# A change to a kernel

A Trainium2 kernel in raw Bass. Each change is traced through the code before it is run; then its result is given, and at the end why.

## The inputs

From the reference program:

~~~python
D_MODEL = 1024
BATCH = 1
SEQ = 256
DEPTH = 2
N_A_LAYERS = max(1, DEPTH // 2)
N_B_LAYERS = DEPTH - N_A_LAYERS
D_RNN = 1536
N_RNN_BLOCKS = 16
RNN_BLOCK = D_RNN // N_RNN_BLOCKS
CONV_WIDTH = 4
RGLRU_C = 8.0
D_FF = -(-8 * D_MODEL // (3 * 256)) * 256
N_HEADS = 16
N_KV_GROUPS = 4
HEADS_PER_GROUP = N_HEADS // N_KV_GROUPS
D_QK = 96
D_V = 64
ROPE_DIMS = D_QK // 4
ROPE_THETA = 500000.0
CMP_BLOCK = 32
CMP_STRIDE = 16
CMP_HIDDEN = 256
SEL_BLOCK = 64
SEL_TOPK = 8
WINDOW = 512
Q_BLOCK = 128
N_BRANCH = 3
EPS = 1e-6
N_MIXERS = 2
N_A = (DEPTH + 1) // N_MIXERS
N_B = DEPTH // N_MIXERS
S5_WIDTH = D_MODEL
S5_GROUP = 16
S5_GROUPS = S5_WIDTH // S5_GROUP
S5_STATE = 64
S5_CHUNK = 128
S5_DT_MIN = 1e-3
S5_DT_MAX = 1e-1
N_HEADS_2 = 8
HEAD_DIM = D_MODEL // N_HEADS_2
ATTN_WIDTH = N_HEADS_2 * HEAD_DIM
MOBA_BLOCK = 256
MOBA_TOPK = 3
ROT_DIM = HEAD_DIM // 4
D_FF_2 = 2816
MACARON_WEIGHT = 0.5
_drawn_inputs = setup_inputs
def setup_inputs(seed=0):
    out = dict(first_inputs(seed))
    for name, value in second_inputs(seed + 1).items():
        if name != "x":
            out[name + "_2"] = value
    return out
def setup_inputs(seed=0):
    import zlib
    import numpy as np
    out = dict(_drawn_inputs(seed))
    spreads = {}
    factors = {'norm_g': 3.683,
     'a_conv_b': 3.6,
     'a_b_ra': 8.0,
     'a_b_ix': 8.0,
     'kv_norm_g': 8.0,
     'cmp_pos_k': 8.0,
     'cmp_pos_v': 3.093,
     'b_gate_bias': 8.0,
     'ffn_norm_2': 3.506,
     'mix_norm_2': 5.904,
     's5_a_re_2': 8.0,
     's5_b_re_2': 2.892,
     's5_b_im_2': 2.913,
     's5_c_re_2': 2.963,
     's5_c_im_2': 2.906,
     'moba_q_norm_2': 8.0,
     'moba_k_norm_2': 8.0}
    for name, (base, spread) in spreads.items():
        noise = np.random.default_rng([zlib.crc32(name.encode()), seed]).standard_normal(out[name].shape)
        drawn = base * np.exp(spread * noise) if base else spread * noise
        out[name] = __import__('jax').numpy.asarray(drawn.astype(out[name].dtype))
    for name, factor in factors.items():
        out[name] = (out[name] * factor).astype(out[name].dtype)
    return out
~~~

## The kernel

This version passes the check below. Parts that the changes do not touch are left out, as marked.

~~~python
from contextlib import ExitStack
import numpy as np
import concourse.bass as bass
import concourse.mybir as mybir
ALU = mybir.AluOpType
ACT = mybir.ActivationFunctionType
AX = mybir.AxisListType
F32 = mybir.dt.float32
F32R = mybir.dt.float32r
I32 = mybir.dt.int32
P = 128
T = 256
# ... lines 13 to 19 left out
GT = 3
# ... lines 21 to 30 left out
SPLIT = 4
# ... lines 32 to 34 left out
NG = 4
CB = 32
CS = 16
NC = (T - CB) // CS + 1
NA_CMASK = 3 * T + P
NA_TAB = NA_CMASK + 2 * NC
MO_TAB = 3 * T + P
NA_V_BANKS = ((5, 6), (7, 3))
# ... lines 43 to 50 left out
NA_SMALL = NA_GATE + 48
ST = 32
CH = 64
# ... lines 54 to 76 left out
HALF = {"w8": 8 * P, "w22": 11 * P, "w12": 6 * P}
# ... lines 78 to 89 left out
        dict(kind="ffn", gain="ffn_11", scale=0.5),
    ]
# ... lines 92 to 98 stand in the diff
def number_phases(phases):
    units, at = [], {k: 0 for k in HALF}
    hg = extra = 0
    for n, ph in enumerate(phases):
        ph["u0"] = len(units)
# ... lines 104 to 116 left out
    for ph in phases:
# ... lines 118 to 120 left out
def two_blocks(nc, ins, out, phases):
    units = number_phases(phases)
    n_halves = 2 * len(units)
    with ExitStack() as ctx:
        def sem(name):
            return ctx.enter_context(nc.semaphore(name))
        base = (nc.sbuf_base + 31) // 32 * 32
        place = [base]
        def sb(name, shape, dt=F32, at=None):
            size = int(np.prod(shape[1:])) * 4
            size = (size + 31) // 32 * 32
            if at is None:
                at = place[0]
                place[0] += size
                assert place[0] <= nc.sbuf_usable_end, (name, place[0])
            return nc.alloc_sbuf_tensor_at(name, list(shape), dt, offset=at)
        class Region:
            def __init__(self, start, end):
                self.at, self.end = start, end
            def sb(self, name, shape, dt=F32):
                size = (int(np.prod(shape[1:])) * 4 + 31) // 32 * 32
                t = sb(name, shape, dt, at=self.at)
                self.at += size
                assert self.at <= self.end, (name, self.at - self.end)
                return t
# ... lines 146 to 169 left out
        region = (place[0], nc.sbuf_usable_end // 32 * 32)
# ... lines 171 to 178 left out
        bank = [nc.alloc_psum_tensor(f"bank{b}", [P, 512], F32) for b in range(8)]
# ... lines 180 to 183 left out
        half_used = sem("half_used")
# ... lines 185 to 211 left out
        for ph in phases:
# ... lines 213 to 223 left out
        def phase_of(kind):
            return next((ph for ph in phases if ph["kind"] == kind), None)
# ... lines 226 to 259 left out
        def rec_f(g):
            slot = GT * (g % 2)
            return xb[:, slot:slot + GT, 0:T]
        na = Region(*region)
        hq = na.sb("hq", [P, 2, KT, T], F32R)
# ... lines 265 to 288 stand in the diff
        na_tab = na.sb("na_tab", [P, NA_TAB])
        na_small = na.sb("na_small", [P, NA_SMALL])
        kc_s = na.sb("kc_s", [P, NG * 32])
        sc_rows = [[prob[2][:, i, :] for i in range(2)], [raw[i][:, HALF["w8"] * 2:HALF["w8"] * 2 + T] for i in range(2)]]
        hk_s = na.sb("hk_s", [P, 2, NG * NC])
# ... lines 294 to 317 left out
        tabs_in = sem("tabs_in")
        hqhi_made = sem("hqhi_made")
        hq_made = sem("hq_made")
# ... lines 321 to 328 stand in the diff
        logits_scaled = sem("logits_scaled")
        gate_turned = sem("gate_turned")
        cmp_done = sem("cmp_done")
# ... lines 332 to 337 stand in the diff
        turned = sem("turned")
# ... lines 339 to 368 left out
        for ph in phases:
# ... lines 370 to 374 left out
        class Attention:
# ... lines 376 to 387 left out
            def step(self, n):
# ... lines 389 to 409 left out
        for ph in phases:
# ... lines 411 to 512 left out
        def _(sp):
            def load(unit, it=0, row_step=0):
                kind, row = units[unit]
                size = 2 * HALF[kind]
                if unit >= RAW:
                    sp.wait_ge(lo_made, 2 * (unit - RAW) + 2 + 2 * row_step * it)
                src = ins[kind]
                if unit == 0:
                    half = size // 2
                    sp.dma_start(raw[0][:, 0:half], src[row, :, 0:half]).then_inc(first_half_in, 16)
                    sp.wait_ge(x_in[0], 16)
                    sp.dma_start(raw[0][:, half:size], src[row, :, half:size]).then_inc(raw_loaded[0], 16)
                    sp.wait_ge(x_in[1], 16)
                    return
                if row_step:
                    src = src[bass.ds(row + row_step * it, 1)].rearrange("a p n -> p (a n)")
                else:
# ... lines 530 to 539 stand in the diff
                if run >= 2 * BODY:
                    trips = run // BODY
                    with sp.Fori(0, trips) as it:
                        for j in range(BODY):
                            load(unit + j, it, BODY)
                    unit += BODY * trips
                else:
                    for j in range(run):
                        load(unit + j)
                    unit += run
                    if unit == RAW and phase_of("rglru"):
                        sp.dma_start(gate_w[:, :, :], ins["gate_w"]).then_inc(gate_w_in, 16)
        @block.gpsimd
        def _(pool):
# ... lines 554 to 629 left out
            def rglru_phase(ph):
                for g in range(4):
                    slot = GT * (g % 2)
# ... lines 633 to 648 left out
            class Turns:
# ... lines 650 to 662 left out
                def rotate(self, src, dst, at, landed):
# ... lines 664 to 671 left out
                    pool.tensor_tensor(self.turn[0:n2, :, :], src[0:n2, :, :], cos, ALU.mult).then_inc(turn_step, 1)
                    pool.wait_ge(turn_step, 2 * n + 2)
                    pool.tensor_tensor(dst[0:n2, :, :], self.turn[0:n2, :, :], buf[0:n2, :, :], ALU.add).then_inc(turned, 1)
                def run(self, items):
                    base = self.n_turns
                    at = [None] * len(items)
                    for i, (src, _, ready) in enumerate(items):
                        pool.wait_ge(*ready)
                        at[i] = self.swap(src, (turned, base + i - 1) if base + i >= 2 else None)
# ... lines 681 to 683 left out
            def nsa_phase(ph):
# ... lines 685 to 696 stand in the diff
                pool.memset(score_c[:, :, :, :], 0.0).then_inc(pads_zero, 1)
                turns = Turns("nsa", na_tab, 12, swap_s, turn_s)
# ... lines 699 to 705 stand in the diff
                    return q_s[:, 2 * v:2 * v + 2, :]
# ... lines 707 to 709 left out
                def join_queries(i):
                    pool.wait_ge(proj_read, base + 13 + 3 * i)
                    for p in range(3):
                        pool.dma_start(q_s[32 * p:32 * p + 32, 12 + 2 * i:14 + 2 * i, :],
                                       q_s[96:P, 6 * i + p:6 * i + p + 4:3, :]).then_inc(joined[2 + i], 16)
# ... lines 715 to 739 left out
            def own(instruction):
                small[0] += 1
                instruction.then_inc(pool_step, 1)
                pool.wait_ge(pool_step, small[0])
# ... lines 744 to 804 left out
        def _(act):
# ... lines 806 to 852 left out
            def project(ph, half0, per_tile):
                for m in range(KT):
                    for j in range(per_tile):
                        split_hi(half0 + m * per_tile + j + SPLIT)
                    if ph["tables"] and m == 5:
                        s5_table()
                    after_tile(ph, m)
# ... lines 860 to 953 left out
            def attention(att, at_step, behind_exps={}):
                def exps(n):
                    job, branch, group, b, keys = att.step(n)
# ... lines 957 to 966 left out
                def keep(n):
                    job, branch, group, b, keys = att.step(n)
# ... lines 969 to 994 left out
            def nsa_phase(ph):
# ... lines 996 to 1004 stand in the diff
                    else:
                        act.wait_ge(joined[2 + u - 6], 48)
                    act.activation(qr_s[0:96, 2 * u:2 * u + 2, :], q_s[0:96, 2 * u:2 * u + 2, :], ACT.Copy).then_inc(q_copied, 1)
                def rows_of_scores(part):
                    act.wait_ge(sc_rows_done, part + 1)
                    for i in range(2):
                        act.activation(sc_rows[part][i], bank[4][:, T * i:T * i + T], ACT.Copy).then_inc(sc_rows_kept, 1)
                def compressed_exps(part):
                    act.wait_ge(sc_ready, part + 1)
                    x = score_c[:, :, 8 * part:8 * part + 8, 0:NC]
                    act.activation(x, x, ACT.Exp).then_inc(sc_exp, 1)
                def compressed_probs(part):
# ... lines 1017 to 1059 stand in the diff
                for j in range(22):
                    split_hi(half0 + j + SPLIT)
# ... lines 1062 to 1176 left out
        def _(dve):
# ... lines 1178 to 1214 left out
            def project(ph, half0, per_tile, banks=(2, 3)):
                for m in range(KT):
                    half = half0 + m * per_tile
                    if per_tile == 2:
                        split_lo(half + SPLIT)
                    dve.wait_ge(half_used, half + per_tile)
                    add_to_h(ph, m, bank[banks[m % 2]])
                    split_lo(half + per_tile - 1 + SPLIT)
                    if ph["next"]:
                        make_hg_lo(ph["next"], ph["next_hg"], m)
                    if ph["prep"] is not None:
                        make_weights(ph, PAIRS + m)
# ... lines 1227 to 1342 left out
            def own(instruction):
                steps[0] += 1
                instruction.then_inc(dve_step, 1)
                dve.wait_ge(dve_step, steps[0])
# ... lines 1347 to 1485 left out
            def attention(att, at_step):
                def maxima(n):
                    job, branch, group, b, keys = att.step(n)
# ... lines 1489 to 1497 left out
                def factor(n):
                    job, branch, group, b, keys = att.step(n)
# ... lines 1500 to 1530 left out
            def nsa_phase(ph):
                half0 = 2 * ph["u0"]
                base = proj_n["nsa"]
                def blocks(dst, src, rows, col, groups, pos):
                    windows = src[rows].rearrange("p g (n j) -> p g n j", j=CS)
                    n_rows = rows.stop - rows.start
                    for part in range(2):
                        dve.tensor_tensor(
                            dst[rows, CS * part:CS * part + CS, col:col + groups * NC].rearrange("p j (g n) -> p j g n", g=groups),
# ... lines 1540 to 1550 stand in the diff
                    x, y, buf = q_s[0:24, 2 * u:2 * u + 2, :], qr_s[0:24, 2 * u:2 * u + 2, :], swap_s[n % 2][0:24, :, :]
                    cos, sin = (na_tab[0:24, a * T:(a + 1) * T][:, None, :].broadcast_to([24, 2, T]) for a in range(2))
                    dve.wait_ge(q_copied, n + 1)
                    dve.wait_ge(swapped[n % 2], 32 * (n // 2 + 3))
                    several([dve.tensor_tensor(y, x, cos, ALU.mult),
                             dve.tensor_tensor(buf, buf, sin, ALU.mult)])
                    dve.tensor_tensor(y, y, buf, ALU.add).then_inc(q_turned, 1)
# ... lines 1558 to 1570 left out
                def compressed_maxima(part):
# ... lines 1572 to 1576 left out
                    dve.tensor_tensor(x, x, top[:, :, :, None].broadcast_to([P, 2, 8, NC]), ALU.subtract).then_inc(sc_ready, 1)
                def compressed_probs(part):
# ... lines 1579 to 1586 left out
                    own(dve.tensor_tensor(den, den, g0, ALU.mult))
# ... lines 1588 to 1594 stand in the diff
                        invert_by_token("nsa")
                    if 2 <= j < 10:
                        dve.wait_ge(hqhi_made, j - 1)
                        dve.scalar_tensor_tensor(hq_lo[:, j - 2, :], h[:, j - 2, :], gain("norm_10", j - 2),
                                                 hq_hi[:, j - 2, :].bitcast(F32), ALU.mult, ALU.subtract).then_inc(hq_made, 1)
                    if j in (1, 2, 4, 6, 8, 10, 12, 14):
                        dve.wait_ge(half_used, half0 + j + 1)
                    if j == 1:
                        take(kc_raw[:, 0, :], bank[0][:, 0:T], rstd[:, :])
                        take(kc_raw[:, 1, :], bank[FIRST_BANK["nsa"]][:, T:2 * T], rstd[:, :]).then_inc(proj_read, 1)
                    if j == 2:
                        take(kc_raw[:, 2, :], bank[1][:, 0:T], rstd[:, :]).then_inc(proj_read, 1)
                    if j == 4:
                        take(vc_raw[:, :, :], two(bank[2][:, :]), twice(rstd)).then_inc(proj_read, 1)
                    if j in (6, 8, 10):
                        take(kk_s[:, j - 6:j - 4, :], two(bank[{6: 3, 8: 0, 10: 1}[j]][:, :]), twice(rstd)).then_inc(proj_read, 1)
                    if j in (12, 14):
                        dst, banks = (v_sel, v_win)[j // 2 - 6], NA_V_BANKS[j // 2 - 6]
                        for b in range(2):
                            dve.tensor_scalar(dst[:, b, :], bank[banks[b]][:, 0:T], rstd_tok[:, b:b + 1], None, ALU.mult)\
                               .then_inc(proj_read, 1)
# ... lines 1616 to 1654 stand in the diff
                                        bank[7][0:96, 0:NG * NC].rearrange("p (g n) -> p g n", g=NG)).then_inc(cmp_kept, 1)
                        dve.wait_ge(cmp_done, 2)
                        dve.wait_ge(pads_zero, 3)
                        for i in range(4):
# ... lines 1659 to 1682 stand in the diff
                    dve.wait_ge(half_used, half0 + 18 + 2 * u)
                    for b in range(2):
                        dve.tensor_scalar(v_s[:, b, T * u:T * u + T], bank[MO_V_BANKS[u][b]][:, 0:T], rstd_tok[:, b:b + 1],
                                          None, ALU.mult).then_inc(proj_read, 1)
                for j in range(22):
# ... lines 1688 to 1691 left out
                    if j < 16 and j % 2:
                        u = j // 2
                        dve.wait_ge(half_used, half0 + j + 1)
# ... lines 1695 to 1887 left out
        def _(pe):
            def three_passes(psum, w_hi_ap, w_lo_ap, x_hi_ap, x_lo_ap, first, last, **kw):
                pe.matmul(psum, w_hi_ap, x_hi_ap, start=first, stop=False, **kw)
                pe.matmul(psum, w_hi_ap, x_lo_ap, start=False, stop=False, **kw)
                return pe.matmul(psum, w_lo_ap, x_hi_ap, start=False, stop=last, **kw)
# ... lines 1893 to 1895 left out
            def weights(half, it=0):
                pe.wait_ge(lo_made, half + 1 + 2 * BODY * it)
                return w_hi[half % SPLIT], w_lo[half % SPLIT]
# ... lines 1899 to 1934 left out
            def project(ph, half0, halves, per_half, x, ready):
                for m in range(KT):
                    if m >= 2:
                        pe.wait_ge(h_written, h_count(ph["hw"], m - 2))
                    k = 0
                    for j in range(halves):
                        hi, lo = weights(half0 + m * halves + j)
                        for q in range(per_half):
                            if m == 0:
                                ready(k)
                            last = wide_passes(bank[2 + m % 2], hi[:, q * P:(q + 1) * P], lo[:, q * P:(q + 1) * P],
                                               x[:, :, k, :], k == 0, k == halves * per_half - 1)
                            k += 1
                        last.then_inc(half_used, 1)
# ... lines 1949 to 2018 left out
            def rglru_phase(ph):
# ... lines 2020 to 2035 left out
                def project_recurrence(ph, half0):
                    def part(m, ks, used=0):
                        for k in ks:
                            hi, lo = weights(half0 + 2 * m + k // 6)
# ... lines 2040 to 2074 left out
            def token_major(half, side, psum):
                hi, lo = weights(half)
# ... lines 2077 to 2086 left out
            def attention(att, score, pv, step_waits, after_scores, at_step):
                def scores(n):
                    job, branch, group, b, keys = att.step(n)
# ... lines 2090 to 2100 left out
                def turn(n):
                    job, branch, group, b, keys = att.step(n)
# ... lines 2103 to 2136 left out
            def nsa_phase(ph):
                half0 = 2 * ph["u0"]
                base = proj_n["nsa"]
                two_from_hg(half0, [bank[0][:, 0:T], bank[FIRST_BANK["nsa"]][:, T:2 * T]], ph["hg"])
                mean_square_by_token(ph["norm"])
                for j, b, c in ((2, 1, 0), (3, 2, 0), (4, 2, 1), (5, 3, 0), (6, 3, 1), (7, 0, 0), (8, 0, 1), (9, 1, 0), (10, 1, 1)):
                    if j in (7, 9):
                        pe.wait_ge(proj_read, base + 1 + (j == 9))
                    from_hg(half0 + j, bank[b][:, c * T:(c + 1) * T])
                for j in range(11, 15):
                    if j == 13:
                        pe.wait_ge(proj_read, base + 4)
                    token_major(half0 + j, (j - 11) % 2, [bank[i] for i in NA_V_BANKS[(j - 11) // 2]])
                pe.wait_ge(hq_made, KT)
                hi, lo = weights(half0 + 15)
                for k in range(KT):
# ... lines 2153 to 2185 stand in the diff
                    pe.wait_ge(joined[2 + part], 48)
                    for e in range(2):
# ... lines 2188 to 2200 left out
                def compressed_probs(part):
# ... lines 2202 to 2204 left out
                    for b in range(2):
                        for a in range(2):
                            g = 2 * part + a
                            last = pe.transpose(bank[6][:, P * (2 * b + a):P * (2 * b + a) + P],
# ... lines 2209 to 2217 stand in the diff
                    for k in range(KT):
# ... lines 2219 to 2239 stand in the diff
                                             start=m == 0, stop=m == 1)
                        last.then_inc(cmp_done, 1)
                        for g in range(NG):
                            for m in range(2):
                                last = pe.matmul(bank[6][:, 64 * g:64 * g + 64], hv_rep[:, m, g, :],
                                                 na_small[:, NA_W2V + 64 * m:NA_W2V + 64 * m + 64], start=m == 0, stop=m == 1)
# ... lines 2246 to 2257 left out
                def step_waits(n):
                    group = att.step(n)[2]
                    pe.wait_ge(q_turned, 4)
                    pe.wait_ge(turned, turn_n["nsa"] + (4 if group < 2 else 8))
                    if n < 4:
# ... lines 2263 to 2270 stand in the diff
                    compressed_rows(1)
                    compressed_probs(0)
                def turned_and_kept():
                    compressed_turn(1)
                    kept_compressed(0)
# ... lines 2276 to 2282 stand in the diff
                def mean_of_heads(u):
                    pe.wait_ge(qksq_made, u + 1)
# ... lines 2285 to 2299 left out
                def values(u):
# ... lines 2301 to 2341 left out
            def s5_phase(ph):
# ... lines 2343 to 2392 left out
                def gate_products(i, columns):
                    side, mp = divmod(i, 4)
                    hi, lo = weights(half0 + 8 + i)
# ... lines 2396 to 2475 left out
        part = w[:, 4 * 96 * g:4 * 96 * (g + 1)]
# ... lines 2477 to 2480 left out
def halves_of(units):
    return [half for u in units for half in np.split(u, 2, axis=1)]
# ... lines 2483 to 2485 left out
    return np.stack([units_8(gate), units_8(up)], axis=1).reshape(-1, P, 2 * KT * P)
# ... lines 2487 to 2489 left out
    tiles = []
# ... lines 2491 to 2497 left out
    return np.stack(tiles, axis=1)
# ... lines 2499 to 2506 left out
def shape_tables():
    masked = np.float32(-1e30)
    q = np.arange(P)
    causal = np.zeros((P, T), np.float32)
    causal[:, P:] = np.where(q[None, :] <= q[:, None], np.float32(0), masked)
    ident = np.eye(P, dtype=np.float32)
    ends = np.arange(NC) * CS + CB - 1
    blocks = [np.where(ends[None, :] <= (q + P * b)[:, None], np.float32(0), masked) for b in range(2)]
    na_tab = np.concatenate([rotary_table(P, 12), causal, ident, *blocks], axis=1).astype(np.float32)
    mo_tab = np.concatenate([rotary_table(P, 16), causal, ident], axis=1).astype(np.float32)
# ... lines 2517 to 2528 stand in the diff
    k_cmp, v_cmp, k_sel, v_sel, k_win, v_win = np.split(kv, np.cumsum([gk, gv, gk, gv, gk]), axis=1)
# ... lines 2530 to 2535 left out
    gate_half = np.concatenate([gates, np.zeros((P, KT * P - gates.shape[1]), gates.dtype)], axis=1)
    arrays = {
        "x": i["x"][0].T.reshape(KT, P, T).transpose(1, 0, 2),
        "w8": np.concatenate([
            units_8(w_in),
# ... lines 2541 to 2547 stand in the diff
            gate_up(*ffn_2[0]),
            units_8(i["s5_w_in_2"][0]), units_k_outer(i["s5_w_glu_2"][0]), units_8(i["s5_w_out_2"][0]),
            gate_up(*ffn_2[1]), gate_up(*ffn_2[2]),
            units_8(qkv[:, :2 * D]), units_moving(qkv[:, 2 * D:], T), units_8(i["moba_w_out_2"][0]),
# ... lines 2552 to 2557 stand in the diff
        "norm_00": i["norm_g"][0, 0], "norm_01": i["norm_g"][0, 1], "norm_10": i["norm_g"][1, 0],
# ... lines 2559 to 2586 left out
        return np.stack([block_pairs(a).reshape(KT, 4, P, 32).transpose(2, 0, 1, 3).reshape(P, KT, P) for a in (re, im)], axis=2)
    def by_row(re, im):
        rows = np.stack([block_pairs(a).reshape(KT, 4, P, 32).transpose(3, 0, 1, 2).reshape(32, KT, 4 * P) for a in (re, im)], axis=2)
# ... lines 2590 to 2594 left out
def kernel(**inputs):
# ... lines 2596 to 2599 left out
    ins = {k[3:]: nc.dram_tensor(k, v.shape, mybir.dt.from_np(v.dtype), kind="ExternalInput").ap()
# ... lines 2601 to 2605 left out
~~~

## The check

Each version is built for the chip and then run in the instruction-level simulator with its race detector on. The run must end, and the outputs must be finite and agree with the reference within bounds. A version can fail by a data race, a semaphore race, a deadlock, NaN or inf, wrong values, a read of memory that it has not written, or a refusal by the build. The simulator fills memory that was never written with NaN and refuses most reads of bytes that still belong to an earlier tile.

## Change 1, to the kernel above

~~~diff
--- before.py
+++ after.py
@@ -92,7 +92,7 @@
 UNITS = {
     "rglru": [("w8", 12), ("w12", 8)],
     "ffn": [("w8", 22), ("w22", 8)],
-    "nsa": [("w8", 26)],
+    "nsa": [("w8", 18)],
     "s5": [("w8", 12)],
     "moba": [("w8", 16)],
 }
@@ -265,24 +265,22 @@
         hq_hi, hq_lo = hq[:, 0], hq[:, 1]
         early = Region(na.at, region[1])
         blk_k = early.sb("blk_k", [P, CB, NG * NC])
-        blk_k_hi = early.sb("blk_k_hi", [P, CB, NG * NC], F32R)
-        blk_k_lo = early.sb("blk_k_lo", [P, CB, NG * NC], F32R)
-        blk_v = blk_k
-        blk_v_hi = early.sb("blk_v_hi", [P, CB, NG * NC], F32R)
-        blk_v_lo = early.sb("blk_v_lo", [P, CB, NG * NC], F32R)
+        blk_v = early.sb("blk_v", [P, CB // 2, NG * NC])
+        vc_other = early.sb("vc_other", [P, 2, T])
+        cmp_w = [early.sb(f"cmp_w{i}", [P, HALF["w8"]])[:, :] for i in range(5)]
         q_s = na.sb("q_s", [P, NH, T])
         qr_s = na.sb("qr_s", [P, NH, T])
         vc_s = na.sb("vc_s", [P, NG, 4, 64])
         na.at = max(na.at, early.at)
         early = Region(na.at, region[1])
-        over_raw = Region(early.at, region[1])
-        hid_t = over_raw.sb("hid_t", [NG * NC, 2, T])
-        gate_f = over_raw.sb("gate_f", [48, T])
+        hid_t, gate_f = vc_other[:, 0, :], vc_other[0:48, 1, :]
+        HID = (slice(0, NG * NC), slice(64, 64 + NG * NC))
         kc_raw = early.sb("kc_raw", [P, NG, T])
         vc_raw = early.sb("vc_raw", [P, 2, T])
         swap_s = [raw[i][:, UNIT_MAX - 2 * T:UNIT_MAX].rearrange("p (a t) -> p a t", a=2) for i in range(2)]
         turn_s = raw[2][:, UNIT_MAX - 2 * T:UNIT_MAX].rearrange("p (a t) -> p a t", a=2)
         prob = [na.sb(f"prob{i}", [P, 4, T]) for i in range(3)]
+        cmp_w += [prob[i].rearrange("p a t -> p (a t)") for i in (2, 0, 1)]
         kk_s = na.sb("kk_s", [P, 2 * NG, T])
         v_sel = na.sb("v_sel", [P, 2, NG * 64])
         v_win = na.sb("v_win", [P, 2, NG * 64])
@@ -321,8 +319,6 @@
         proj_read = sem("proj_read")
         pads_zero = sem("pads_zero")
         blk_made = sem("blk_made")
-        blkhi_made = sem("blkhi_made")
-        blklo_made = sem("blklo_made")
         cmp_gelu = sem("cmp_gelu")
         cmp_turned = sem("cmp_turned")
         hid_kept = sem("hid_kept")
@@ -332,6 +328,9 @@
         cmp_kept = sem("cmp_kept")
         q_copied = sem("q_copied")
         joined = [sem(f"joined{i}") for i in range(4)]
+        cmp_in = [sem(f"cmp_in{i}") for i in range(2)]
+        cmp_late = sem("cmp_late")
+        cmp_used = sem("cmp_used")
         q_turned = sem("q_turned")
         swapped = [sem(f"swapped{i}") for i in range(2)]
         turn_step = sem("turn_step")
@@ -530,10 +529,18 @@
                     src = src[row]
                 sp.dma_start(raw[unit % RAW][:, 0:size], src).then_inc(raw_loaded[unit % RAW], 16)
             sp.dma_start(vec[:, :], ins["vec"]).then_inc(consts_in, 16)
+            def load_last_compression():
+                for i in range(8, 12):
+                    sp.wait_ge(cmp_used, i - 7)
+                    sp.dma_start(cmp_w[i - 8], ins["cmp"][i]).then_inc(cmp_late, 16)
+            nsa = phase_of("nsa")
+            stop = nsa["u0"] + 12 if nsa else None
             unit = 0
             while unit < len(units):
+                if unit == stop:
+                    load_last_compression()
                 run = 1
-                while unit + run < len(units) and units[unit + run][0] == units[unit][0]:
+                while unit + run < len(units) and units[unit + run][0] == units[unit][0] and unit + run != stop:
                     run += 1
                 if unit < RAW:
                     run = min(run, RAW)
@@ -685,12 +692,26 @@
                 load_tables(ph)
                 half0 = 2 * ph["u0"]
                 base = proj_n["nsa"]
+                def load_compression(i):
+                    pool.wait_ge(half_used, half0 + i)
+                    pool.dma_start(cmp_w[i], ins["cmp"][i]).then_inc(cmp_in[i // 4], 16)
+                for i in range(3):
+                    load_compression(i)
                 pool.wait_ge(proj_read, base + 2)
                 for p in range(3):
                     pool.dma_start(kc_raw[32 * p:32 * p + 32, 3, :], kc_raw[96:P, p, :]).then_inc(joined[0], 16)
+                for i in range(3, 5):
+                    load_compression(i)
+                pool.wait_ge(proj_read, base + 3)
+                for e in range(2):
+                    pool.dma_start(vc_other[64 * e:64 * e + 64, :, :], vc_raw[64 - 64 * e:P - 64 * e, :, :]).then_inc(joined[0], 16)
+                load_compression(5)
                 pool.wait_ge(proj_read, base + 6)
                 for p in range(3):
                     pool.dma_start(kk_s[32 * p:32 * p + 32, 6:8, :], kk_s[96:P, p:p + 4:3, :]).then_inc(joined[1], 16)
+                for i in range(6, 8):
+                    pool.wait_ge(blk_made, 2 + 8 * (i - 6))
+                    load_compression(i)
                 pool.wait_ge(tabs_in, 32)
                 pool.wait_ge(half_used, half0 + 15)
                 pool.memset(hv_rep[:, :, :, :], 0.0).then_inc(pads_zero, 1)
@@ -699,7 +720,7 @@
                 keys = [kk_s[:, 2 * i:2 * i + 2, :] for i in range(4)]
                 turns.run([(keys[0], keys[0], (proj_read, base + 4)), (keys[1], keys[1], (proj_read, base + 5)),
                            (keys[2], keys[2], (proj_read, base + 6)), (keys[3], keys[3], (joined[1], 48))])
-                pool.wait_ge(half_used, half0 + 32)
+                pool.wait_ge(cmp_used, 12)
                 pool.memset(vc_s[:, :, :, :], 0.0).then_inc(pads_zero, 1)
                 turned0 = turn_n["nsa"]
                 def query(v):
@@ -996,9 +1017,6 @@
                 half0 = 2 * ph["u0"]
                 base = proj_n["nsa"]
                 att = Attention("nsa")
-                def hi_of_blocks(dst, src, made):
-                    act.wait_ge(blk_made, made)
-                    act.activation(dst[:, :, :], src[:, :, :], ACT.Copy).then_inc(blkhi_made, 1)
                 def copy_queries(u):
                     if u < 6:
                         act.wait_ge(proj_read, base + 11 + u)
@@ -1017,43 +1035,39 @@
                     act.wait_ge(pc_turned, part + 1)
                     act.activation(prob_c[:, :, 2 * part:2 * part + 2, :], bank[6][:, :].rearrange("p (b g q) -> p b g q", b=2, g=2),
                                    ACT.Copy).then_inc(pc_kept, 1)
-                for j in range(42):
+                for j in range(26):
                     split_hi(half0 + j + SPLIT)
                     if j == 1:
                         root(ph["norm"])
                         root_by_token("nsa")
                     if 2 <= j < 10:
                         act.activation(hq_hi[:, j - 2, :], h[:, j - 2, :], ACT.Copy, scale=gain("norm_10", j - 2)).then_inc(hqhi_made, 1)
-                    if j == 8:
-                        hi_of_blocks(blk_k_hi, blk_k, 2)
-                    if j == 11:
-                        hi_of_blocks(blk_v_hi, blk_v, 6)
                     if j == 13:
                         keep_mask(att, 2)
-                    if j == 31:
-                        for side in range(2):
-                            act.wait_ge(half_used, half0 + 24 + 8 * side)
-                            act.activation(hid_t[:, side, :], bank[side][0:NG * NC, 0:T], ACT.Gelu_apprx_tanh).then_inc(cmp_gelu, 1)
-                    if j == 34:
+                    if j == 15:
+                        for side in (1, 0):
+                            act.wait_ge(cmp_used, 12 - 4 * side)
+                            act.activation(hid_t[HID[side], :], bank[side][HID[side], 0:T], ACT.Gelu_apprx_tanh).then_inc(cmp_gelu, 1)
+                    if j == 18:
                         act.wait_ge(gate_lin, 2)
                         act.activation(gates_s[:, :, :], gates_s[:, :, :], ACT.Sigmoid).then_inc(gates_made, 1)
-                    if j >= 32 and j % 2:
-                        copy_queries((j - 32) // 2)
-                    if j == 38:
+                    if j >= 16 and j % 2:
+                        copy_queries((j - 16) // 2)
+                    if j == 22:
                         copy_queries(6)
-                    if j == 40:
+                    if j == 24:
                         rows_of_scores(0)
-                    if j == 41:
+                    if j == 25:
                         compressed_exps(0)
                 def last_weights():
-                    for j in (42, 43):
+                    for j in (26, 27):
                         split_hi(half0 + j + SPLIT)
                 def last_rows():
                     rows_of_scores(1)
                     copy_queries(7)
                 attention(att, {1: lambda: copy_queries(5), 2: last_rows, 7: lambda: compressed_exps(1), 9: lambda: compressed_probs(1)},
                           {1: last_weights, 2: lambda: compressed_probs(0)})
-                project(ph, half0 + 44, 1)
+                project(ph, half0 + 28, 1)
             def moba_phase(ph):
                 half0 = 2 * ph["u0"]
                 att = Attention("moba")
@@ -1540,11 +1554,19 @@
                             windows[:, :, part:part + NC, :].rearrange("p g n j -> p j g n"),
                             pos[rows, CS * part:CS * part + CS][:, :, None, None].broadcast_to([n_rows, CS, groups, NC]), ALU.add)\
                            .then_inc(blk_made, 1)
-                def lo_of_blocks(dst, src, hi, n):
-                    dve.wait_ge(blkhi_made, n)
-                    dve.tensor_tensor(dst[:, :, :], src[:, :, :], hi[:, :, :].bitcast(F32), ALU.subtract).then_inc(blklo_made, 1)
+                def pairs_of_blocks():
+                    for step in range(2):
+                        rows = slice(64 * step, 64 * step + 64)
+                        for e in range(2):
+                            windows = (vc_raw if e == step else vc_other)[rows].rearrange("p g (n j) -> p g n j", j=CS)
+                            for part in range(2):
+                                dve.tensor_tensor(
+                                    blk_v[rows, 8 * part:8 * part + 8, 2 * NC * e:2 * NC * e + 2 * NC].rearrange("p j (g n) -> p j g n", g=2),
+                                    windows[:, :, part:part + NC, step:CS:2].rearrange("p g n j -> p j g n"),
+                                    na_small[rows, CB + CS * part + step:CB + CS * part + CS:2][:, :, None, None].broadcast_to([64, 8, 2, NC]),
+                                    ALU.add).then_inc(blk_made, 1)
                 def keep_queries(u):
-                    dve.wait_ge(half_used, half0 + 32 + 2 * u + 2)
+                    dve.wait_ge(half_used, half0 + 16 + 2 * u + 2)
                     dve.scalar_tensor_tensor(q_s[:, 2 * u:2 * u + 2, :], two(bank[NA_Q_BANKS[u]][:, :]), 96.0 ** -0.5,
                                              twice(rstd), ALU.mult, ALU.mult).then_inc(proj_read, 1)
                 def turn_queries(u, n):
@@ -1588,7 +1610,7 @@
                     dve.tensor_tensor(x, x, den[:, :, :, None].broadcast_to([P, 2, 8, NC]), ALU.mult).then_inc(pc_made, 1)
                 spills_done(dve, len(PREP_TILES[0]))
                 own(dve.memset(kc_raw[96:P, 3, :], 0.0))
-                for j in range(42):
+                for j in range(26):
                     split_lo(half0 + j + SPLIT)
                     if j == 1:
                         invert(ph["norm"])
@@ -1616,39 +1638,32 @@
                     if j == 7:
                         dve.wait_ge(tabs_in, 32)
                         dve.wait_ge(proj_read, base + 2)
-                        dve.wait_ge(joined[0], 48)
+                        dve.wait_ge(joined[0], 80)
                         blocks(blk_k, kc_raw, slice(0, P), 0, NG, na_small[:, 0:CB])
                     if j == 9:
-                        dve.wait_ge(blklo_made, 1)
                         dve.wait_ge(proj_read, base + 3)
-                        own(dve.memset(blk_v[:, :, :], 0.0))
-                        for e in range(2):
-                            blocks(blk_v, vc_raw, slice(64 * e, 64 * e + 64), 2 * NC * e, 2, na_small[:, CB:2 * CB])
-                    if j == 8:
-                        lo_of_blocks(blk_k_lo, blk_k, blk_k_hi, 1)
-                    if j == 11:
-                        lo_of_blocks(blk_v_lo, blk_v, blk_v_hi, 2)
+                        pairs_of_blocks()
                     if j == 15:
                         dve.wait_ge(half_used, half0 + 16)
                         dve.tensor_tensor(gate_f[:, :], bank[4][0:48, 0:T], rstd[0:48, :], ALU.mult).then_inc(logits_scaled, 1)
-                    if j == 19:
+                    if j == 15:
                         for b in range(2):
                             dve.wait_ge(gate_turned, 1)
                             dve.tensor_tensor(gates_s[:, b, :], bank[4][:, T + 64 * b:T + 64 * b + 48], na_small[:, NA_GATE:NA_GATE + 48],
                                               ALU.add).then_inc(gate_lin, 1)
-                    if j == 34:
+                    if j == 18:
                         dve.wait_ge(cmp_turned, 1)
                         dve.wait_ge(pads_zero, 1)
-                        turned_t = bank[5][:, 0:4 * 64].rearrange("p (s m n) -> p s m n", s=2, m=2)
-                        dve.tensor_copy(hk_s[:, :, :], turned_t[:, 0, :, 0:NG * NC]).then_inc(hid_kept, 1)
+                        keys_t, values_t = (bank[5 + side][:, 0:2 * 64].rearrange("p (m n) -> p m n", m=2) for side in range(2))
+                        dve.tensor_copy(hk_s[:, :, :], keys_t[:, :, 0:NG * NC]).then_inc(hid_kept, 1)
                         for m in range(2):
                             for e in range(2):
                                 for a in range(2):
                                     at = 2 * NC * e + NC * a
                                     dve.tensor_copy(hv_rep[:, m, 2 * a + e, :].rearrange("p (i n) -> p i n", i=4)[:, :, 0:NC],
-                                                    turned_t[:, 1, m, at:at + NC][:, None, :].broadcast_to([P, 4, NC]))\
+                                                    values_t[:, m, at:at + NC][:, None, :].broadcast_to([P, 4, NC]))\
                                        .then_inc(hid_kept, 1)
-                    if j == 36:
+                    if j == 20:
                         dve.wait_ge(cmp_done, 1)
                         own(dve.memset(kc_s[0:96, :], 0.0))
                         dve.tensor_copy(kc_s[0:96, :].rearrange("p (g n) -> p g n", g=NG)[:, :, 0:NC],
@@ -1659,24 +1674,24 @@
                             rows = slice(32 * i, 32 * i + 32)
                             dve.tensor_copy(vc_s[rows, :, i, :], bank[6][rows, 0:NG * 64].rearrange("p (g v) -> p g v", g=NG))\
                                .then_inc(cmp_kept, 1)
-                    if j >= 32 and j % 2:
-                        keep_queries((j - 32) // 2)
-                    if j in (35, 37, 39):
-                        turn_queries((j - 35) // 2, (j - 35) // 2)
-                    if j == 40:
+                    if j >= 16 and j % 2:
+                        keep_queries((j - 16) // 2)
+                    if j in (19, 21, 23):
+                        turn_queries((j - 19) // 2, (j - 19) // 2)
+                    if j == 24:
                         turn_queries(6, 3)
-                    if j == 41:
+                    if j == 25:
                         masked_scores(0)
                         compressed_maxima(0)
                 def last_weights():
-                    for j in (42, 43):
+                    for j in (26, 27):
                         split_lo(half0 + j + SPLIT)
                 def last_queries():
                     keep_queries(5)
                     compressed_probs(0)
                 attention(Attention("nsa"), {0: last_queries, 2: last_weights,
                                              3: lambda: masked_scores(1), 6: lambda: compressed_maxima(1), 8: lambda: compressed_probs(1)})
-                project(ph, half0 + 44, 1)
+                project(ph, half0 + 28, 1)
             def moba_phase(ph):
                 half0 = 2 * ph["u0"]
                 def keep_values(u):
@@ -2153,33 +2168,33 @@
                     last = three_passes(bank[4][0:48, 0:T], hi[:, 48 * k:48 * k + 48], lo[:, 48 * k:48 * k + 48],
                                         hq_hi[:, k, :], hq_lo[:, k, :], k == 0, k == KT - 1)
                 last.then_inc(half_used, 1)
-                for j in range(16, 24):
-                    hi, lo = weights(half0 + j)
-                    if j == 16:
-                        pe.wait_ge(proj_read, base + 10)
-                        pe.wait_ge(tabs_in, 32)
-                        pe.wait_ge(blklo_made, 1)
+                pe.wait_ge(proj_read, base + 10)
+                pe.wait_ge(tabs_in, 32)
+                pe.wait_ge(blk_made, 10)
+                def key_product(i, q):
+                    tok = 4 * i + q
+                    slot = 2 * i if i < 4 else i - 4
+                    return pe.matmul(bank[0][HID[0], 0:T], blk_k[0:96, tok, :], cmp_w[slot][0:96, T * q:T * q + T], start=tok == 0, stop=tok == CB - 1)
+                def value_product(i, q):
+                    pair = 4 * i + q
+                    return pe.matmul(bank[1][HID[1], 0:T], blk_v[:, pair, :], cmp_w[2 * i + 1][:, T * q:T * q + T], start=pair == 0, stop=pair == CB // 2 - 1)
+                for i in range(4):
+                    pe.wait_ge(cmp_in[i // 2], 64)
                     for q in range(4):
-                        tok = 4 * (j - 16) + q
-                        w = slice(T * q, T * q + T)
-                        last = three_passes(bank[0][0:NG * NC, 0:T], blk_k_hi[0:96, tok, :], blk_k_lo[0:96, tok, :], hi[0:96, w], lo[0:96, w],
-                                            tok == 0, tok == CB - 1)
-                    last.then_inc(half_used, 1)
-                    if j == 18:
+                        keys = key_product(i, q)
+                        values = value_product(i, q)
+                    keys.then_inc(cmp_used, 1)
+                    values.then_inc(cmp_used, 1)
+                    if i == 1:
                         pe.wait_ge(logits_scaled, 1)
                         for b in range(2):
                             last = pe.transpose(bank[4][:, T + 64 * b:T + 64 * b + 48], gate_f[:, P * b:P * b + P], na_tab[0:48, 3 * T:3 * T + 48])
                         last.then_inc(gate_turned, 1)
-                for j in range(24, 32):
-                    hi, lo = weights(half0 + j)
-                    if j == 24:
-                        pe.wait_ge(blklo_made, 2)
+                pe.wait_ge(cmp_late, 64)
+                for i in range(4, 8):
                     for q in range(4):
-                        tok = 4 * (j - 24) + q
-                        w = slice(T * q, T * q + T)
-                        last = three_passes(bank[1][0:NG * NC, 0:T], blk_v_hi[:, tok, :], blk_v_lo[:, tok, :], hi[:, w], lo[:, w],
-                                            tok == 0, tok == CB - 1)
-                    last.then_inc(half_used, 1)
+                        last = key_product(i, q)
+                    last.then_inc(cmp_used, 1)
                 def compressed_rows(part):
                     pe.wait_ge(cmp_kept, 5)
                     pe.wait_ge(proj_read, base + 13 + 3 * part)
@@ -2209,9 +2224,7 @@
                                                 score_c[:, b, 4 * g:4 * g + 4, :].rearrange("p h n -> p (h n)"), na_tab[:, 3 * T:3 * T + P])
                     last.then_inc(pc_turned, 1)
                 def query_half(j):
-                    u = (j - 32) // 2
-                    if j in (36, 40):
-                        pe.wait_ge(cmp_gelu, (j - 32) // 4)
+                    u = (j - 16) // 2
                     if j % 2 == 0 and u in NA_Q_FREED:
                         pe.wait_ge(proj_read, base + 11 + NA_Q_FREED[u])
                     hi, lo = weights(half0 + j)
@@ -2219,21 +2232,21 @@
                         last = three_passes(bank[NA_Q_BANKS[u]][:, j % 2 * T:(j % 2 + 1) * T], hi[:, P * k:P * k + P], lo[:, P * k:P * k + P],
                                             hq_hi[:, k, :], hq_lo[:, k, :], k == 0, k == KT - 1)
                     last.then_inc(half_used, 1)
-                for j in range(32, 42):
+                for j in range(16, 26):
                     query_half(j)
-                    if j == 39:
+                    if j == 23:
                         compressed_rows(0)
-                    if j == 40:
+                    if j == 24:
                         compressed_turn(0)
-                    if j == 34:
+                    if j == 18:
                         pe.wait_ge(cmp_gelu, 2)
                         for side in range(2):
                             for m in range(2):
-                                at = 64 * (2 * side + m)
-                                last = pe.transpose(bank[5][:, at:at + NG * NC], hid_t[:, side, P * m:P * m + P],
-                                                    na_tab[0:NG * NC, 3 * T:3 * T + NG * NC])
+                                at = 64 * m
+                                last = pe.transpose(bank[5 + side][:, at:at + NG * NC], hid_t[HID[side], P * m:P * m + P],
+                                                    na_tab[HID[side], 3 * T + HID[side].start:3 * T + HID[side].stop])
                         last.then_inc(cmp_turned, 1)
-                    if j == 36:
+                    if j == 20:
                         pe.wait_ge(hid_kept, 9)
                         for m in range(2):
                             last = pe.matmul(bank[7][0:96, 0:NG * NC], na_small[:, NA_W2K + 96 * m:NA_W2K + 96 * m + 96], hk_s[:, m, :],
@@ -2263,8 +2276,8 @@
                         pe.wait_ge(mask_kept, 1)
                         pe.wait_ge(proj_read, base + 13 + n)
                 def last_queries():
-                    query_half(42)
-                    query_half(43)
+                    query_half(26)
+                    query_half(27)
                 def kept_compressed(part):
                     pe.wait_ge(pc_kept, part + 1)
                 def rows_and_probs():
@@ -2276,7 +2289,7 @@
                 attention(att, score, pv, step_waits, last_queries,
                           {1: rows_and_probs, 2: turned_and_kept,
                            4: lambda: pe.wait_ge(sc_read, 8), 9: lambda: compressed_probs(1), 10: lambda: kept_compressed(1)})
-                project(ph, half0 + 44, 1, 8, hq,
+                project(ph, half0 + 28, 1, 8, hq,
                         lambda k: pe.wait_ge(o_made, job_n["nsa"] + 2 * (k // 2) + 2))
             def moba_phase(ph):
                 half0 = 2 * ph["u0"]
@@ -2517,12 +2530,12 @@
     return na_tab, mo_tab
 def rows_padded(a, rows=P):
     return np.concatenate([a, np.zeros((rows - a.shape[0],) + a.shape[1:], a.dtype)])
-def compression(w, dims, copies):
-    w = w.reshape(4, 8, dims, T).transpose(0, 2, 1, 3)
-    w = np.concatenate([w] * copies, axis=1)
-    if w.shape[1] < P:
-        w = np.concatenate([w, np.zeros((4, P - w.shape[1], 8, T), w.dtype)], axis=1)
-    return w.reshape(4, P, 8 * T)
+def compression_halves(w_k, w_v):
+    w_k = rows_padded(w_k.reshape(CB, 96, T).transpose(1, 0, 2))
+    w_v = w_v.reshape(CB // 2, P, T).transpose(1, 0, 2)
+    keys = [w_k[:, 4 * i:4 * i + 4].reshape(P, 4 * T) for i in range(8)]
+    values = [w_v[:, 4 * i:4 * i + 4].reshape(P, 4 * T) for i in range(4)]
+    return np.stack([half for pair in zip(keys, values) for half in pair] + keys[4:])
 def lay_out(i):
     gk, gv = NG * 96, NG * 64
     kv = i["kv_w"]
@@ -2541,7 +2554,6 @@
             gate_up(*ffn_gu[0]),
             paired([*four_heads(k_cmp), *halves_of(units_8(v_cmp)), *four_heads(k_sel), *four_heads(k_win),
                     *halves_of(units_moving(v_sel, T)), *halves_of(units_moving(v_win, T)), gate_half,
-                    *halves_of(compression(i["cmp_w1_k"], 96, 1)), *halves_of(compression(i["cmp_w1_v"], 64, 2)),
                     *four_heads(w_q[:, :NH * 96])]),
             units_8(i["b_w_o"][0]),
             gate_up(*ffn_gu[1]),
@@ -2552,6 +2564,7 @@
             gate_up(*ffn_2[3])]),
         "w22": np.concatenate([units_k(w) for w in [*i["ffn_w_down"], *i["ffn_w_down_2"].reshape(4, FF, D)]]),
         "w12": units_k(i["a_w_out"][0]),
+        "cmp": compression_halves(i["cmp_w1_k"], i["cmp_w1_v"]),
         "gate_w": block_diagonal([i["a_w_ra"][0], i["a_w_ix"][0]]),
     }
     vectors = {
~~~

### Trace

1. Hunks in order.
- UNITS: "nsa" goes from 26 to 18 units.
- Layout: the hi/lo block tiles go; `blk_v` is halved, `vc_other` and `cmp_w[0..4]` are added, `cmp_w[5..7]` = prob[2], prob[0], prob[1]; `hid_t` and `gate_f` move into `vc_other`.
- Semaphores: `blkhi_made` and `blklo_made` go; `cmp_in[2]`, `cmp_late`, `cmp_used` come.
- SP: four late loads at unit u0+12, and runs cut there.
- Pool: eight weight loads, two `vc_other` copies, `vc_s` memset wait moved to `cmp_used`.
- ACT: block copies removed, Gelu at j=15, indices down by 16.
- DVE: `pairs_of_blocks`, wait 80, transposes read from banks 5 and 6, indices down by 16.
- PE: single fp32 products into bank 0 partitions 0-59 and bank 1 partitions 64-123.
- Host: `compression_halves` and input "cmp".

2. Do the halves still add up? 18 units are 36 halves: 0-15 projections and gates, 16-27 queries (`range(16, 26)` plus 26, 27), 28-35 `project(ph, half0 + 28, ...)`. Sixteen halves leave the host list and sixteen leave the loops. `last_weights` splits 30 and 31, and `project` starts at 32. Consistent. The raw-tail scratch (`UNIT_MAX - 2 * T`) belongs to fixed slots and is independent of which unit is in them.

3. Bytes after `hq`. NC = 15, so NG*NC = 60. blk_k 0-7680, blk_v -11520, vc_other -13568, cmp_w0 -17664, cmp_w1 -21760, cmp_w2 -25856, cmp_w3 -29952, cmp_w4 -34048. q_s is 0-16384, qr_s -32768, vc_s -36864. The early part ends below na.at, so the footprint shrinks. A prob tile is 4*256 = 1024 floats, exactly HALF["w8"].

4. Does cmp_w[6] or [7] destroy raw keys or values? prob[0] lies on `kc_raw` and prob[1] on `vc_raw`. Pool does `pool.wait_ge(blk_made, 2 + 8 * (i - 6))`: 2 for i=6, 10 for i=7. `blocks` gives 2 increments, `pairs_of_blocks` 2*2*2 = 8. DVE began those only after `joined[0]` at 80, so the DMAs reading both raw tiles have landed too. Safe. cmp_w[5] is prob[2], past `vc_raw`.

5. `joined[0]`: three DMAs of 16 plus two of 16 make 80, and the wait asks for all. `cmp_in[0]` takes loads 0-3, `cmp_in[1]` 4-7, each waited at 64; `cmp_late` has four, waited at 64. The Trainium skill's DMA page says that only a full count proves landing when DMAs share a semaphore; every wait here is full.

6. Slots and late reuse. Pair loop i=0 uses slots 0,1; i=1: 2,3; i=2: 4,5; i=3: 6,7. The host stack is k0,v0,...,k3,v3,k4..k7, which matches. `cmp_used` after i=0 is 1 (keys) and 2 (values), then 3 and 4. SP waits `i - 7` = 1,2,3,4 for slots 0,1,2,3, each the count of that slot's last reader. Then `key_product(4..7)` reads slot i-4 = 0..3. The total reaches 12.

7. Is there a cycle? SP reaches u0+12 after loading u0+11; with four raw slots that load needs lo of halves through half0+15, made at DVE j=11. PE then needs `proj_read` base+10 (DVE j=14), `blk_made` 10 (j=9) and Pool's loads. At i=1 PE waits `logits_scaled`; DVE j=15 splits half 19 first (needs half 15 used, already done), scales the logits, then waits `gate_turned`, which PE gives after i=1. cmp_used 4 is thus reached, SP issues the late loads, and PE finishes. ACT at j=15 has split half 19 before blocking on 8 and 12. Halves 16-19 are ready, so PE passes query 18 and waits `cmp_gelu` 2. No cycle.

8. Pool's own order: loads 0-2, key joins, loads 3-4, value swaps (base+3, DVE j=4), load 5, then base+6 (DVE j=10), loads 6-7. DVE j=7 waits 80, needing only half 4 and base+3. Pool's later `cmp_used` 12 precedes the `vc_s` memset; DVE asks `pads_zero` 3 only at j=20. That closes, and it also covers cmp_w4, which overlaps vc_s.

9. Gelu sides: `for side in (1, 0)` waits 8, then 12. After the pair loop all values are done (8); all keys at 12. ACT reads bank 1 while PE writes bank 0, so no PSUM collision. The removed waits at j=36 and 40 are covered by `cmp_gelu` 2 at j=18, before queries 20 and 24.

10. Operands. `value_product` has K=128 and M=60 with output from partition 64, a legal column start. Its two operands are both F32, starting at partition 0. The side-1 transpose takes `hid_t` rows 64-123 and identity rows 64-123, columns 3T+64..3T+123: the diagonal block. The PSUM page warns that different row tiles must not write one bank together; here the rows-0 transposes go to bank 5 and the rows-64 ones to bank 6. Both banks' earlier v_sel data was read under `proj_read` base+10. Bank 6 is rewritten at j=20 only after `hid_kept` 9 (1 + 8). NA_Q_BANKS is left out, so a clash of u=0 with bank 6 cannot be excluded from the page.

11. Values by index. Host row of w_v is pair*128 + step*64 + d. For step=0, e=1 the source is `vc_other[0:64]` = `vc_raw[64:128]`; for step=1, e=1, `vc_raw[64:128]`. Window offset `step:CS:2` at part 1, k=3 gives token 16+step+6 and pair 11: 2*11+step = 22+step, right. Columns 30e..30e+29 fill 60, so no unwritten column or row remains. Positions in both row halves were already used by the old loop. Inputs start in the same quadrant, and dims are [64,8,2,15].

12. `vc_other` reuse: `gate_f` is written at j=15, after DVE's j=9 reads, whose completion reached PE by `blk_made`, but is there an order for DVE itself? It waits `half_used` half0+16, which does not carry blk_made; however PE gives it only after `weights(half0 + 15)` has waited `lo_made` half0+16, which DVE makes at j=11, after the j=9 reads, so this wait covers them and closes the write after read. `hid_t` is written after PE saw blk_made 10. q_s tile 11 overwrites it long after the j=18 transpose, which precedes query half 19. q_s tile 0 over blk_k waits `half_used` half0+18, after all products.

13. First writes of cmp_w0. `pool.wait_ge(half_used, half0 + i)` at i=0 proves PE has left the previous phase. DVE in `nsa_phase` also calls `spills_done(dve, len(PREP_TILES[0]))` before touching kc_raw, so prep tiles share some of this region, and `make_weights` can run on DVE after the last half. Pool has only `load_tables(ph)` in front, whose body is left out, as are the prep tile addresses. This stays open.

14. Weighing: counts, slots, overlays and indices all close. The riskiest new access is Pool's early DMA into cmp_w[0..5]; only `pool.wait_ge(half_used, half0 + i)` and the unseen `load_tables` guard loads 0-2, so a data race is the first alternative. Among the overlays that can be read, cmp_w[6] over kc_raw is closed by the `blk_made` wait. The forecast is a pass.

Verdict before the run: it passes the check (chance of passing: 70 in 100).

### Result

The version passed the check. It also gave the right result on a Trainium2 chip.

## Why change 1 passed

A near version failed with a data race:

~~~text
PsumBankConflict: PSUM bank conflict (core 0): PE WRITE(bank5) and the earlier PE WRITE(bank5) both use PSUM bank 5, partitions 0-31, and nothing orders them: the earlier instruction is PE instruction #2794 and engine PE is only synchronized with PE instructions through #2720. PSUM collision: two Tensor Engine matmuls from different row tiles (stationary operands at SBUF partitions 0 and 64, tiling mode 64x128) write the same PSUM bank quadrant (partitions 0-127 and 0-127) without ordering. The PE array runs different row tiles of one tiling mode concurrently; on trn2 this is NRT error 1004 (PSUM_COLLISION) at 4 or more fp32 columns per matmul and silently wrong sums at 1-2 columns.
[cut]
~~~

From that version to this one:

~~~diff
--- before.py
+++ after.py
@@ -1655,6 +1655,6 @@
                         dve.wait_ge(cmp_turned, 1)
                         dve.wait_ge(pads_zero, 1)
-                        turned_t = bank[5][:, 0:4 * 64].rearrange("p (s m n) -> p s m n", s=2, m=2)
-                        dve.tensor_copy(hk_s[:, :, :], turned_t[:, 0, :, 0:NG * NC]).then_inc(hid_kept, 1)
+                        keys_t, values_t = (bank[5 + side][:, 0:2 * 64].rearrange("p (m n) -> p m n", m=2) for side in range(2))
+                        dve.tensor_copy(hk_s[:, :, :], keys_t[:, :, 0:NG * NC]).then_inc(hid_kept, 1)
                         for m in range(2):
                             for e in range(2):
@@ -1662,5 +1662,5 @@
                                     at = 2 * NC * e + NC * a
                                     dve.tensor_copy(hv_rep[:, m, 2 * a + e, :].rearrange("p (i n) -> p i n", i=4)[:, :, 0:NC],
-                                                    turned_t[:, 1, m, at:at + NC][:, None, :].broadcast_to([P, 4, NC]))\
+                                                    values_t[:, m, at:at + NC][:, None, :].broadcast_to([P, 4, NC]))\
                                        .then_inc(hid_kept, 1)
                     if j == 20:
@@ -2243,6 +2243,6 @@
                         for side in range(2):
                             for m in range(2):
-                                at = 64 * (2 * side + m)
-                                last = pe.transpose(bank[5][:, at:at + NG * NC], hid_t[HID[side], P * m:P * m + P],
+                                at = 64 * m
+                                last = pe.transpose(bank[5 + side][:, at:at + NG * NC], hid_t[HID[side], P * m:P * m + P],
                                                     na_tab[HID[side], 3 * T + HID[side].start:3 * T + HID[side].stop])
                         last.then_inc(cmp_turned, 1)
~~~

The easiest place to break is the pair of transposes at PE `j == 18`. The layout now puts key hidden rows at partitions 0-59 and value rows at 64-123 (`HID`), so `hid_t[HID[side], ...]` gives stationary operands starting at partitions 0 and 64: two row tiles. Each output covers partitions 0-127, and no wait separates side 0 from side 1.

The deciding rule, from the PSUM page and repeated in the message, is that different row tiles of one tiling mode must not write one bank quadrant unordered; disjoint columns do not help. The near version sent all four transposes to `bank[5]`, at columns `64 * (2 * side + m)`. Its message describes this: two PE writes to bank 5, operands at 0 and 64, tiling mode 64x128. As printed it gives instruction numbers but no source line; the differing lines make the pair these transposes.

Here `bank[5 + side]` gives each row tile its own bank, and DVE reads `keys_t` and `values_t` from those banks. In the printed lines bank 6 is written again only after `pe.wait_ge(hid_kept, 9)`, which counts the one key copy and eight value copies. In the kernel before the change, both sides of `hid_t` started at partition 0, one row tile, so sharing bank 5 was sound.

The trace in hindsight. The forecast was right. Step 10 decided it: it cited the row-tile warning, placed rows-0 transposes in bank 5 and rows-64 transposes in bank 6, and counted `hid_kept` as 1 + 8. Step 14 nevertheless ranked Pool's early loads as riskiest, not this pair.

Step 2 is too broad in calling the raw-tail scratch independent of the unit in the slot: a w22 unit is 2816 floats and would cover `sc_rows`, which starts at `HALF["w8"] * 2` = 2048, so the tail is not free while the slot holds a w22 unit. Step 12 is incomplete: `vc_other` spans bytes 11520-13568, so q_s tiles 11, 12 and 13 overlap it, and tile 12 comes first, by `join_queries(0)` after base+13. That needs half 21, behind the transposes.

Steps 10 and 13 left `NA_Q_BANKS`, `load_tables` and the prep tiles open; the simulator reported no conflict there. Step 7's four raw slots are inferred.

To carry over. When a layout change moves one of two matmul or transpose operands from partition 0 to partition 64, check whether the two now form different row tiles writing one PSUM bank. If they are of one tiling mode, write the same bank quadrant and nothing orders them, give each its own bank or order them with a wait or an explicit drain, even at disjoint columns.
